# A change to a kernel

A Trainium2 kernel in Tile. Each change is traced through the code before it is run; then its result is given, and at the end why.

## The inputs

From the reference program:

~~~python
D_MODEL = 1024
BATCH = 1
SEQ = 1024
DEPTH = 1
PLE_DIM = 256
D_RG = D_MODEL // 2
RG_BLOCKS = 8
RG_BLOCK = D_RG // RG_BLOCKS
CONV_WIDTH = 4
RG_C = 8.0
D_HG = D_MODEL // 2
HG_HEAD_DIM = 128
HG_HEADS = D_HG // HG_HEAD_DIM
HG_CHUNK = 64
D_MIX = D_RG + D_HG
D_IN = 2 * D_RG + 4 * D_HG
EPS = 1e-6
DEPTH_2 = 2
CHUNK = 64
Q_BLOCK = 128
N_A = DEPTH_2 // 2
N_B = DEPTH_2 - N_A
ALPHA = (2.0 * DEPTH_2) ** 0.25
BETA = (8.0 * DEPTH_2) ** -0.25
A_HEAD_DIM = 64
A_HEADS = D_MODEL // A_HEAD_DIM
LORA_W = 64
LORA_A = 64
LORA_G = 128
GN_EPS = 64e-5
B_HEAD_DIM = 64
B_HEADS = D_MODEL // (2 * B_HEAD_DIM)
SUBLN_EPS = 1e-5
REL_BUCKETS = 32
REL_MAX_DIST = 128
D_FF = 4 * D_MODEL
LN_EPS = 1e-5
_drawn_inputs = setup_inputs
def setup_inputs(seed=0):
    out = dict(first_inputs(seed))
    for name, value in second_inputs(seed + 1).items():
        if name != "x":
            out[name + "_2"] = value
    return out
def setup_inputs(seed=0):
    import zlib
    import numpy as np
    out = dict(_drawn_inputs(seed))
    spreads = {}
    factors = {'rg_ba': 8.0,
     'rg_bx': 7.06,
     'hg_lb': 8.0,
     'ple_norm_w': 3.186,
     'b_ple_gate': 3.121,
     'a_w1_2': 8.0,
     'a_w2_2': 8.0,
     'a_a0_2': 7.095,
     'a_k_k_2': 6.255,
     'a_k_a_2': 5.414,
     'a_lnx_g_2': 5.913,
     'a_lnx_b_2': 8.0,
     'b_subln_g_2': 5.21}
    for name, (base, spread) in spreads.items():
        noise = np.random.default_rng([zlib.crc32(name.encode()), seed]).standard_normal(out[name].shape)
        drawn = base * np.exp(spread * noise) if base else spread * noise
        out[name] = __import__('jax').numpy.asarray(drawn.astype(out[name].dtype))
    for name, factor in factors.items():
        out[name] = (out[name] * factor).astype(out[name].dtype)
    return out
~~~

## The kernel

This version passes the check below. Parts that the changes do not touch are left out, as marked.

~~~python
import math
from contextlib import ExitStack
import concourse.bass as bass
from concourse import mybir
F32 = mybir.dt.float32
F32R = mybir.dt.float32r
I32 = mybir.dt.int32
AF = mybir.ActivationFunctionType
ALU = mybir.AluOpType
AX = mybir.AxisListType
PSUM = bass.MemoryType.PSUM
DRAM = bass.MemoryType.DRAM
# ... lines 13 to 37 left out
        self.a, self.na, self.b, self.n, self.at = a, na, b, na + nb, {}
# ... lines 39 to 42 left out
        self.at[tag] = i + 1
        return (self.a if i % self.n < self.na else self.b).tile(shape, dtype, tag=tag, **kw)
class Net:
# ... lines 46 to 50 left out
    def pool(self, ctx, name, bufs, side="left", space=None):
# ... lines 52 to 83 left out
        hi = wp.tile([P, nk, n], F32R, tag="wh", name="wh")
# ... lines 85 to 90 left out
                raw = wp.tile([P, kk, width], F32, tag="wr", name="wr", bufs=self.wraw)
# ... lines 92 to 96 left out
    def mm3(self, ps, wl, xr, ks, first=True, last=True):
        nc = self.nc
        n = len(ks)
        for i, k in enumerate(ks):
            ah, al = wl(k)
            bh, bl = xr(k)
            nc.tensor.matmul(out=ps, lhsT=ah, rhs=bh, start=first and i == 0, stop=False)
# ... lines 104 to 111 left out
            ps = pp.tile([P, 512], F32, tag="ax", name="psT", bufs=self.axb)
# ... lines 113 to 293 left out
            pr = pp.tile([P, 512], F32, tag="ax", name="pr")
            nc.tensor.matmul(out=pr, lhsT=self.gw["rg_wa"][:, j], rhs=y, start=True, stop=True)
            pi = pp.tile([P, 512], F32, tag="ax", name="pi")
# ... lines 297 to 368 left out
            pv = pp.tile([P, 512], F32, tag="ax", name="pv")
# ... lines 370 to 390 left out
            pk = pp.tile([P, 512], F32, tag="ax", name="pk")
# ... lines 392 to 395 left out
            psc = pp.tile([P, 512], F32, tag="ax", name="psc")
# ... lines 397 to 403 left out
            pds = [pp.tile([P, 512], F32, tag="ax", name="pd") for b in range(2)]
# ... lines 405 to 417 left out
            po = pp.tile([P, 512], F32, tag="ax", name="po")
# ... lines 419 to 437 left out
            py = pp.tile([P, 512], F32, tag="ax", name="py")
# ... lines 439 to 457 left out
            pt = ep.tile([P, 2, T], F32, name="pt")
# ... lines 459 to 461 left out
                ps = pp.tile([P, 512], F32, tag="ax", name="psp")
# ... lines 463 to 536 left out
    def stage3a(self, cx, xf, abd, vd, wkv):
        nc, t = self.nc, self.t
        with ExitStack() as ctx:
# ... lines 540 to 544 left out
            kp = self.pool(ctx, "ks", NK)
# ... lines 546 to 562 left out
                raw = wp.tile([P, D], F32, tag="wr", name="lraw", bufs=2)[:48]
# ... lines 564 to 567 left out
                    raw = wp.tile([P, D], F32, tag="wr", name="lraw", bufs=2)
# ... lines 569 to 585 left out
                raw = wp.tile([P, NK, n], F32, tag="wr", name="lraw", bufs=2)
# ... lines 587 to 595 left out
            def lora1(ps, w, i, h, k, first, last):
                mx = mix1(i, k, h, "lm", 2)
                self.mm3(ps, lambda _: (w[0][:, k], w[1][:, k]), lambda _: mx, range(1), first, last)
            def steps_mix(i, h, dst):
                return [lambda k=k: dst.append(mix1(i, k, h, "m")) for k in range(NK)]
            def unit_v(nh, q):
                return self.unit(wp, t["a_w_v_2"][0], 2 * q * P, 2, [512 * nh], 512)
            def steps_v(h, xv, first=None):
                t0 = h * H2
                st = {"w": first}
                def step(nh, q):
                    if q == 0:
                        st["ps"] = [pp.tile([P, 512], F32, tag="ax", name="psv") for _ in range(4)]
                    ps = st["ps"]
                    wh, wl = st.pop("w", None) or unit_v(nh, q)
                    for m in range(4):
                        self.mm3(
                            ps[m],
                            lambda k: (xv[2 * q + k][0][:, cols(m)], xv[2 * q + k][1][:, cols(m)]),
                            lambda k: (wh[:, k], wl[:, k]), range(2), q == 0, q == 3,
                        )
                        if q == 3:
                            v = wk.tile([P, 512], F32, tag="wk", name="v")
                            v3 = v.rearrange("p (b j n) -> p b j n", b=2, n=64)
                            nc.scalar.copy(out=v3, in_=ps[m].rearrange("p (j b n) -> p b j n", b=2, n=64))
                            nc.sync.dma_start(
                                out=vd[t0 + m * P : t0 + m * P + P, :, 256 * nh : 256 * nh + 256],
                                in_=v.rearrange("p (b x) -> p b x", b=2),
                            )
                return [lambda nh=nh, q=q: step(nh, q) for nh in range(2) for q in range(4)]
            def dense(nm, f, x):
                wh, wl = self.unit(wp, t[nm][0], 0, NK, [f * P], P)
                p = pp.tile([P, 512], F32, tag="mm", name="psrk", bufs=3)
                self.mm3(p, lambda k: (wh[:, k], wl[:, k]), lambda k: x[k], range(NK))
                return p
            def steps_k(xk, ks, n16):
                st = {}
                def step(f):
                    if f == 0:
                        st["pn"] = pp.tile([P, 512], F32, tag="lo", name="pn", bufs=1)[:48]
                    pn = st["pn"]
                    p = dense("a_w_k_2", f, xk)
                    kr = kp.tile([P, 512], F32, tag="kr", name="kr")
                    nc.scalar.copy(out=kr, in_=p)
                    sq = wk.tile([P, 512], F32, tag="wk", name="sq")
                    self.act(sq, p, AF.Square, scale=self.vec["a_k_k_2"][:, f : f + 1])
                    w = self.heads[:, 14 - 2 * f : 62 - 2 * f]
                    nc.tensor.matmul(out=pn, lhsT=w, rhs=sq, start=f == 0, stop=f == NK - 1)
                    ks.append(kr)
                    if f == NK - 1:
                        s, y, a = (wk.tile([P, 512], F32, tag="wk", name=n)[:48] for n in ("s16", "y16", "a16"))
                        self.ts(s, pn, 1e-24, ALU.max)
                        self.newton(y, a, s)
                        yr = lp.tile([48, 512], F32R, tag="n16", name="n16")
                        nc.scalar.copy(out=yr, in_=y)
                        self.tt(yr[32:48], y[32:48], yr[32:48].bitcast(F32), ALU.subtract)
                        n16.append(yr)
                return [lambda f=f: step(f) for f in range(NK)]
            def steps_wa(h, out):
                st = {}
                def step(i, k):
                    if k == 0:
                        st["ps"] = pp.tile([P, 512], F32, tag="lo", name="psl", bufs=1)
                        st["w"] = lora_w(("a_w1_2", "a_a1_2")[i], 64)
                    ps = st["ps"]
                    lora1(ps, st["w"], (1, 4)[i], h, k, k == 0, k == NK - 1)
                    if k == NK - 1:
                        x = wk.tile([P, H2], F32, tag="wk", name="sx")
                        self.act(x, ps, (AF.Tanh, AF.Copy)[i])
                        xh = lp.tile([P, H2], F32R, tag=f"th{i}", name="th")
                        if i == 0:
                            out.append(lp.tile([P, H2], F32R, tag="tl", name="tl"))
                        out.append(xh)
                        r = slice(64 * i, 64 * i + 64)
                        nc.scalar.copy(out=xh, in_=x)
                        self.tt(out[0][r], x[r], xh[r].bitcast(F32), ALU.subtract)
                return [lambda i=i, k=k: step(i, k) for i in range(2) for k in range(NK)]
            def steps_g(h):
                st = {}
                def step(k):
                    if k == 0:
                        st["ps"] = pp.tile([P, 512], F32, tag="lo", name="psl", bufs=1)
                        st["w"] = lora_w("a_g1_2", 128)
                    lora1(st["ps"], st["w"], 5, h, k, k == 0, k == NK - 1)
                    if k == NK - 1:
                        g = wk.tile([P, H2], F32, tag="wk", name="g")
                        self.sigmoid(g, st["ps"])
                        self.split(self.sgh[:, half(h)], self.sgl[:, half(h)], g)
                return [lambda k=k: step(k) for k in range(NK)]
            def steps_r(h, xr, ks, n16, la):
                tail = []
                def step(f):
                    if f < NK:
                        ps = self.time_mix_pe(pp, f, n16[0], la, cst)
                        pr = dense("a_w_r_2", f, xr)
                    if len(tail) > 1 or f >= NK:
                        self.time_mix_bonus(pp, *tail.pop(0))
                    if f < NK:
                        tail.append(self.time_mix(wk, f, h, pr, ks[f], ps, cst, abd))
                return [lambda f=f: step(f) for f in range(NK + 2)]
            def weave(main, *sides):
                for i, s in enumerate(main):
                    for sd in sides:
                        for z in sd[len(sd) * i // len(main) : len(sd) * (i + 1) // len(main)]:
                            z()
                    s()
            xv = []
            first = unit_v(0, 0)
            weave(steps_mix(3, 0, xv))
            consts()
            def solves(q):
                kw = {"tag": "ax"} if q else {"tag": "mm", "bufs": 3}
                s = w.solve(q, lambda name: pp.tile([P, 512], F32, name=name, **kw))
                return s["scores"] + s["start"] + s["subs"] + s["finish"]
            for h in range(2):
                xk, xr, xv2, ks, n16, la = [], [], [], [], [], []
                weave(steps_v(h, xv, first), steps_mix(2, h, xk), steps_wa(h, la), solves(0) if h else [])
                weave(steps_k(xk, ks, n16), steps_mix(0, h, xr), steps_g(h), [lambda: None] * 40 + solves(1) if h else [])
# ... lines 714 to 720 stand in the diff
        return w
    def newton(self, y, a, x):
        self.ts(y.bitcast(I32), x.bitcast(I32), -0.5, ALU.mult, MAGIC, ALU.add)
        for _ in range(3):
            self.tt(a, x, y, ALU.mult)
            self.stt(a, a, -0.5, y, ALU.mult, ALU.mult)
            self.stt(y, a, 1.5, y, ALU.add, ALU.mult)
    def time_mix_pe(self, pp, f, n16, la, cst):
        nc = self.nc
        tl = la[0]
        ps = []
        for b in range(2):
            r = slice(64 * b, 64 * b + 64)
            w = cst["w2"][b]
            p = pp.tile([P, 512], F32, tag="ax", name="psl2")
            nc.tensor.matmul(out=p, lhsT=w[:, cols(f)], rhs=la[1 + b], start=True, stop=False)
            nc.tensor.matmul(out=p, lhsT=w[r, cols(f)], rhs=tl[r], start=False, stop=True)
            ps.append(p)
        pn = pp.tile([P, 512], F32, tag="ax", name="pnb")
        nc.tensor.matmul(out=pn, lhsT=cst["b48"][:, f], rhs=n16, start=True, stop=True)
        return ps[0], ps[1], pn
    def time_mix(self, wk, f, h, pr, kr, ps, cst, abd):
        nc = self.nc
        pw, pa, pn = ps
        hv = cst["hv"]
        def tmp(name):
            return wk.tile([P, 512], F32, tag="wk", name=name)
        def v3(x):
            return x.rearrange("p (c n) -> p c n", n=64)
        fc = slice(f, f + 1)
        sg = tmp("sg")
        self.sigmoid(sg, pw, hv[:, 0, fc])
        ta = tmp("ta")
        self.act(ta, pa, AF.Tanh, scale=0.5, bias=hv[:, 1, fc])
        kk = tmp("kk")
        self.stt(kk, kr, self.vec["a_k_k_2"][:, fc], pn, ALU.mult, ALU.mult)
        cs = tmp("cs")
        art = wk.tile([P, 8, 2, 64], F32, tag="ab", name="art", bufs=2)
        bkt = wk.tile([P, 8, 2, 64], F32, tag="ab", name="bkt", bufs=2)
        nc.vector.tensor_tensor_scan(out=cs, data0=self.scan, data1=sg, initial=0.0, op0=ALU.mult, op1=ALU.add)
        pt = wk.tile([P, 8, 65], F32, tag="pt", name="pt", bufs=2)
        nc.gpsimd.memset(pt[:, :, 0:1], 1.0)
        self.act(pt[:, :, 1:65], v3(cs), AF.Exp, scale=-WDEC)
        ip = sg
        self.act(ip, cs, AF.Exp, scale=WDEC)
        nc.scalar.copy(out=self.pc[:, f, 8 * h : 8 * h + 8], in_=pt[:, :, 64])
        aa, rr, bb, kt = art[:, :, 0], art[:, :, 1], bkt[:, :, 0], bkt[:, :, 1]
        self.tt(aa, v3(kk), pt[:, :, 0:64], ALU.mult)
        self.stt(kk, ta, 1.0, kk, ALU.add, ALU.mult)
        self.act(ta, ta, AF.Identity, scale=hv[:, 2, fc], bias=hv[:, 3, fc])
        self.stt(bb, v3(kk), -0.5, v3(ip), ALU.mult, ALU.mult)
        self.tt(ta, kr, ta, ALU.mult)
        self.tt(kt, v3(ta), v3(ip), ALU.mult)
        self.tt(rr, v3(pr), pt[:, :, 1:65], ALU.mult)
        pd = ip
        self.tt(v3(pd), rr, kt, ALU.mult)
        for n, x in enumerate((art, bkt)):
            nc.sync.dma_start(out=abd[n, f * P : f * P + P, 8 * h : 8 * h + 8], in_=x)
        return f, h, pd, cst
    def time_mix_bonus(self, pp, f, h, pd, cst):
        nc = self.nc
        pb = pp.tile([P, 512], F32, tag="ax", name="pb")
        for m in range(4):
            nc.tensor.matmul(out=pb[:, 2 * m : 2 * m + 2], lhsT=pd[:, cols(m)], rhs=cst["rk"][:, f], start=True, stop=True)
        nc.scalar.copy(
            out=self.bonus[:, 4 * h : 4 * h + 4, 2 * f : 2 * f + 2], in_=pb[:, 0:8].rearrange("p (m n) -> p m n", n=2)
        )
    def stage3b(self, abd, vd, yod, wkv):
        nc, t = self.nc, self.t
        NC, GQ = T // 64, wkv.GQ
        with ExitStack() as ctx:
            mp = [self.pool(ctx, "merge0", 1), None]
            gps = [None] + [self.pool(ctx, f"grp{i}", 1) for i in (1, 2)]
            wkv.op = self.pool(ctx, "off", 2)
            gps[0] = self.pool(ctx, "grp0", 1)
            gp = self.pool(ctx, "grp", 2)
            mp[1] = self.pool(ctx, "merge1", 1)
            qp = self.pool(ctx, "seq", 2)
            gn = self.pool(ctx, "gn", 1)
            ep = self.pool(ctx, "epi", 2)
# ... lines 801 to 827 left out
            late = []
            work, NS = {}, 12
            for c in range(NC):
# ... lines 831 to 859 left out
                if late:
                    fill[2] += late.pop(0)
# ... lines 862 to 866 left out
                if c % 2 == 1:
                    out = self.wkv_out(ep, bank, c // 2, y, lg, lb, g2h, g2l, vd, yod)
                    late += [[out[0]], [out[1]]]
            for l in late:
# ... lines 871 to 1051 left out
    def tail(self, fx, wa, srcd, pre, pd, w, resd, ln1, w1, w2, ln2, outd, feats):
# ... lines 1053 to 1057 left out
        with ExitStack() as ctx:
# ... lines 1059 to 1089 left out
            def outer(m, q, us, nk, act, first):
# ... lines 1091 to 1093 left out
                if first:
# ... lines 1095 to 1322 left out
        qa = qp.tile([P, 2, H2], F32R, tag="qa", name="qa")
# ... lines 1324 to 1382 left out
                pt = ek.tile([P, NT, P], F32, tag="pt", name="pt")
# ... lines 1384 to 1494 left out
class Wkv:
# ... lines 1496 to 1522 left out
            qa, qb = (pool.tile([P, 8, 64], F32, tag=n, name=n, bufs=1) for n in ("qa", "qb"))
# ... lines 1524 to 1580 left out
    def merge(self, sp, bank, c):
# ... lines 1582 to 1584 left out
        def first():
# ... lines 1586 to 1606 left out
        return [first, second]
# ... lines 1608 to 1612 left out
    same = (i[:, None] // 64) == (i[None, :] // 64)
# ... lines 1614 to 1653 left out
~~~

## The check

Each version is built for the chip and then run in the instruction-level simulator with its race detector on. The run must end, and the outputs must be finite and agree with the reference within bounds. A version can fail by a data race, a semaphore race, a deadlock, NaN or inf, wrong values, a read of memory that it has not written, or a refusal by the build. The simulator fills memory that was never written with NaN and refuses most reads of bytes that still belong to an earlier tile. Tile gives a tile its slot at its first write; tiles of one tag take their slots in the order in which the code first writes them, while other ready work may be reordered; a deadlock over slots is found when the kernel is built.

## Change 1, to the kernel above

~~~diff
--- before.py
+++ after.py
@@ -714,7 +714,10 @@
                 if h == 0:
                     cx.close()
                     w = wkv()
-                    weave(steps_r(h, xr, ks, n16, la), steps_mix(3, 1, xv2))
+                    mixes = steps_mix(3, 1, xv2)
+                    weave(steps_r(h, xr, ks, n16, la), mixes[:3])
+                    for z in mixes[3:]:
+                        z()
                 else:
                     weave(steps_r(h, xr, ks, n16, la))
                 xv, first = xv2, None
~~~

### Trace

1. The diff has one hunk, in the `h == 0` branch of stage3a. `steps_mix(3, 1, xv2)` is built once and named `mixes`. Its first 3 closures stay woven with `steps_r`, and closures 3 to 7 are called in order after that weave. The tiles touched are tag `m` and whatever temporaries `mix1` takes. No PSUM tag, shape or operand changes.

2. Are all eight closures still called exactly once? `steps_mix` returns `for k in range(NK)`. `D_MODEL` 1024 over 128 gives NK = 8, matching `ks` over f in 0..7. `steps_r` has `NK + 2` = 10 steps. The old slice `8*i//10 : 8*(i+1)//10` gives nothing at i=0, k=0 at i=1, k=3 at i=4, nothing at i=5, k=4 at i=6 and k=7 at i=9. The new slice `3*i//10 : 3*(i+1)//10` gives k=0 at i=3, k=1 at i=6 and k=2 at i=9. The plain loop then runs k=3..7. Eight calls in rising k result, so `xv2` is filled in the same index order.

3. Could a closure bind a changed variable? `lambda k=k: dst.append(mix1(i, k, h, "m"))` binds k by default, while `i`, `h` and `dst` are parameters of that `steps_mix` call (3, 1, `xv2`). The new `z` in stage3a does not reach the closures, and `weave` has its own local `z`. `w = wkv()` still precedes both forms, and `solves` reads that `w` only at h=1.

4. Is `xv2` complete before its first reader? The printed reader is `steps_v(1, xv, None)`, after `xv, first = xv2, None`. Its q=0 step reads `xv[0]` and `xv[1]`, and q=3 reads `xv[6]` and `xv[7]`. The plain loop finishes before h becomes 1, so the list has 8 entries and every tile has its writer earlier in program order. Tile derives the read-after-write waits from those accesses.

5. Does the first-write order within tag `m` change? During `steps_r` the printed code makes no other `m` tile: `dense` takes `wr`, `wh` and `mm`, and `time_mix` takes `wk`, `ab` and `pt`. The sequence stays xk and xr of half 0, then the eight of `xv2`, then xk of half 1. Any rotation by call count also keeps its sequence.

6. Can a later `xv2` write wait for a slot that is never freed? The last readers of xk came in `steps_k`, and those of old xv in `steps_v`, both before this branch. The readers of xr are the eight `dense("a_w_r_2", f, xr)` calls, all issued by step f=7. Moving mixes later puts more releases ahead of them. The count of `m` slots is in left-out lines, but no slot owner gains a later reader here.

7. What of the `wk` ring, where `pd = ip = sg` is kept for the bonus? `time_mix(f)` takes sg, ta, kk and cs. At f=2 the bonus pops entry 0 before `time_mix(2)`, so sg(0) spans ta, kk and cs of its own step and four tiles of f=1. Mixes between f=0 and f=2's bonus were two (i=1, i=2) and are now none. For f=3's tile, released in step 5, mixes at i=4 and i=5 were one and are now none. For f=5, released in step 7, they were two and are now one. For f=7, released in step 9, they were two and are now one (k=2). Whatever `mix1` takes from `wk`, the pressure inside each held span does not rise.

8. Do five mixes in a row hold something open? At f=8 and f=9 the two tail entries are popped, so no pd is pending when k=3 starts. The old h=0 lead-in `weave(steps_mix(3, 0, xv))` runs eight mixes back to back with no sides, and each returns only the tile that goes into `dst`. Temporaries therefore have their last reader inside the same call or an already traced operation.

9. Could the PE side suffer? Accumulation groups in `ax`, `mm` and `lo` open and close inside `steps_r` calls, and no matmul moves relative to another. Half 1's matmuls wait for `xv2`, which costs time only. `xf` must still be alive at the moved reads: `cx.close()` precedes both old and new mixes, and the loop stays inside the same `with ExitStack()`. The `mix1` body is left out, but it gets the same arguments.

10. Weighing: arithmetic, operands and the order within tag `m` are unchanged. The riskiest new access is the write of `xv2[3..7]` after the whole `steps_r` weave, closed by the loop finishing before `xv, first = xv2, None`. The forecast is a pass, with the left-out `mix1` temporaries as the small remaining doubt.

Verdict before the run: it passes the check (chance of passing: 95 in 100).

### Result

The version passed the check.

## Why change 1 passed

A near version deadlocked:

~~~text
DeadlockException: Deadlock detected!
Tile pt_8700 (needed by I-8701, InstMemset from kernel.py::765) is waiting for a slot of tag 'pt' (without tag= or offset=, a tile's tag is its name) of pool 'wk3b' (bufs=2); all of that tag's slots are held by pt_8564, pt_8629.
Tile mh_7491 (needed by I-7493, InstTensorCopy from kernel.py::70) is waiting for a slot of tag 'mh' (without tag= or offset=, a tile's tag is its name) of pool 'mix' (bufs=10); all of that tag's slots are held by mh_6757, mh_6977, mh_7132, mh_7145, mh_7152, mh_7334, mh_7341, mh_7412, mh_7419, mh_7484.
[cut]
~~~

From that version to this one:

~~~diff
--- before.py
+++ after.py
@@ -708,8 +708,7 @@
                 s = w.solve(q, lambda name: pp.tile([P, 512], F32, name=name, **kw))
                 return s["scores"] + s["start"] + s["subs"] + s["finish"]
-            late = []
             for h in range(2):
                 xk, xr, xv2, ks, n16, la = [], [], [], [], [], []
-                weave(steps_v(h, xv, first), late, steps_mix(2, h, xk), steps_wa(h, la), solves(0) if h else [])
+                weave(steps_v(h, xv, first), steps_mix(2, h, xk), steps_wa(h, la), solves(0) if h else [])
                 weave(steps_k(xk, ks, n16), steps_mix(0, h, xr), steps_g(h), [lambda: None] * 40 + solves(1) if h else [])
                 if h == 0:
@@ -718,5 +717,6 @@
                     mixes = steps_mix(3, 1, xv2)
                     weave(steps_r(h, xr, ks, n16, la), mixes[:3])
-                    late = mixes[3:] + [lambda: None] * len(mixes[3:])
+                    for z in mixes[3:]:
+                        z()
                 else:
                     weave(steps_r(h, xr, ks, n16, la))
~~~

Code and message decide this together. `steps_v` runs `for nh in range(2) for q in range(4)`, so the first tiles of `xv2` are read again in steps 4 to 7, after step 3 has read tiles 6 and 7. All eight tiles must therefore be live at once.

The near version wove `late` beside `steps_mix(2, h, xk)`. Its ten entries over eight main steps put `xv2` 3, 4 and 5 before steps 0, 1 and 2, each followed by an `xk` tile, then 6 and 7 before step 3. The message gives `mh` bufs=10. Before tile 7 the ten slots hold seven `xv2` tiles and three `xk` tiles. The holder ids match: 6757, 6977 and 7132 alone, three pairs 7 apart, then `mh_7484`. The waiting `mh_7491` is likely `xv2` tile 7, since the message does not name the list.

Step 3 needs that tile. `xv2` slots come free only at step 4 and later, and `xk` slots only in `steps_k`. The `pt` wait is likely downstream.

The line that prevents this is `for z in mixes[3:]:` with `z()`. With it, all eight `xv2` tiles are written before any `xk` tile of half 1. Two spare slots then take `xk` 0 and 1, and the next waits for tile 0's release after step 4, which depends on no later mix.

On a chip. No chip run of this version is shown, and a pass in the simulator leaves that open.

The trace in hindsight. The forecast was right. Step 5 decided it: the eight `xv2` tiles come before the `xk` tiles of half 1. Step 4 lists q=0 and q=3 but leaves out the second pass over `nh`, which keeps every tile live, so the slot risk was only half seen.

Step 8 is false in "returns only the tile that goes into `dst`": `steps_v` reads `xv[2 * q + k][0]` and `[1]`, so two parts come back. Step 9 is false in "`ax`, `mm` and `lo` open and close inside `steps_r` calls": its printed calls take only `ax` and `mm`.

Steps 6 and 8 rested on left-out lines, the `m` slot count and the `mix1` body. The pass settles both doubts for this order at build time.

To carry over. When writes of tiles are moved into a weave with another producer of the same tag, count the slots held just before the last tile that a consumer step needs, and include the consumer's second pass over the early tiles.
